# A change to a kernel

A Trainium2 kernel in raw Bass. Each change is traced through the code before it is run; then its result is given, and at the end why.

## The inputs

From the reference program:

~~~python
D_MODEL = 1024
BATCH = 1
SEQ = 256
DEPTH = 1
DEC_BATCH = 1
DEC_SEQ = 32
PAST_LEN = 256
CHUNK = 64
Q_BLOCK = 128
ATT_WIDTH = D_MODEL // 2
HEAD_DIM = 64
N_HEADS = ATT_WIDTH // HEAD_DIM
IDX_HEADS = 8
IDX_DIM = 64
TOPK_MAX = 256
POOL_WIDTH = D_MODEL - ATT_WIDTH
POOL_WINDOWS = (2, 4, 8, 16)
POOL_GROUPS = 4
POOL_GROUP_WIDTH = POOL_WIDTH // POOL_GROUPS
POOL_PAST = 15
N_EXPERTS = 32
TOP_K = 4
D_FF = D_MODEL
SWIGLU_LIMIT = 7.0
SWIGLU_ALPHA = 1.702
LN_EPS = 1e-5
DEEPNORM_ALPHA = (2 * DEPTH) ** 0.25
DEEPNORM_BETA = (8 * DEPTH) ** -0.25
Q_OFF = 0
K_OFF = Q_OFF + N_HEADS * HEAD_DIM
V_OFF = K_OFF + HEAD_DIM
QI_OFF = V_OFF + HEAD_DIM
KI_OFF = QI_OFF + IDX_HEADS * IDX_DIM
WI_OFF = KI_OFF + IDX_DIM
U_OFF = WI_OFF + IDX_HEADS
IN_COLS = U_OFF + POOL_WIDTH
kernel_name = "hymba_dsa_pool_moe_deepnorm_stream"
_drawn_inputs = setup_inputs
def setup_inputs(seed: int = 0) -> dict:
    key = jax.random.key(seed)
    ks = jax.random.split(key, 24)
    f32 = jnp.float32
    nrm = lambda k, shape: jax.random.normal(k, shape, f32)
    w_in = nrm(ks[7], (DEPTH, D_MODEL, IN_COLS)) * D_MODEL ** -0.5
    w_in = w_in.at[:, :, V_OFF:QI_OFF].multiply(DEEPNORM_BETA)
    return {
        'x_prompt': nrm(ks[0], (BATCH, SEQ, D_MODEL)),
        'x_sample': nrm(ks[1], (DEC_BATCH, DEC_SEQ, D_MODEL)),
        'cache_k': nrm(ks[2], (DEPTH, DEC_BATCH, PAST_LEN, HEAD_DIM)),
        'cache_v': nrm(ks[3], (DEPTH, DEC_BATCH, PAST_LEN, HEAD_DIM)),
        'cache_kidx': nrm(ks[4], (DEPTH, DEC_BATCH, PAST_LEN, IDX_DIM)),
        'state_pool': nrm(ks[5], (DEPTH, DEC_BATCH, POOL_PAST, POOL_WIDTH)),
        'ln0_g': 1.0 + 0.02 * nrm(ks[6], (D_MODEL,)),
        'ln0_b': 0.02 * nrm(ks[8], (D_MODEL,)),
        'w_in': w_in,
        'w_o': nrm(ks[9], (DEPTH, D_MODEL, D_MODEL)) * (D_MODEL ** -0.5) * DEEPNORM_BETA,
        'pool_w': nrm(ks[10], (DEPTH, POOL_GROUPS, POOL_GROUP_WIDTH, POOL_GROUP_WIDTH)) * POOL_GROUP_WIDTH ** -0.5,
        'pool_scale': 1.0 + 0.02 * nrm(ks[11], (DEPTH, POOL_WIDTH)),
        'ln1_g': 1.0 + 0.02 * nrm(ks[12], (DEPTH, D_MODEL)),
        'ln1_b': 0.02 * nrm(ks[13], (DEPTH, D_MODEL)),
        'w_router': nrm(ks[14], (DEPTH, D_MODEL, N_EXPERTS)) * D_MODEL ** -0.5,
        'b_router': 0.01 * nrm(ks[15], (DEPTH, N_EXPERTS)),
        'w1': nrm(ks[16], (DEPTH, N_EXPERTS, D_MODEL, 2 * D_FF)) * D_MODEL ** -0.5,
        'b1': 0.01 * nrm(ks[17], (DEPTH, N_EXPERTS, 2 * D_FF)),
        'w2': nrm(ks[18], (DEPTH, N_EXPERTS, D_FF, D_MODEL)) * (D_FF ** -0.5) * DEEPNORM_BETA,
        'b2': 0.01 * nrm(ks[19], (DEPTH, N_EXPERTS, D_MODEL)),
        'ln2_g': 1.0 + 0.02 * nrm(ks[20], (DEPTH, D_MODEL)),
        'ln2_b': 0.02 * nrm(ks[21], (DEPTH, D_MODEL)),
    }
def setup_inputs(seed=0):
    import zlib
    import numpy as np
    out = dict(_drawn_inputs(seed))
    spreads = {}
    factors = {'pool_scale': 3.45,
     'b_router': 3.426,
     'b1': 8.0,
     'b2': 8.0,
     'ln2_g': 2.946,
     'ln2_b': 2.749}
    for name, (base, spread) in spreads.items():
        noise = np.random.default_rng([zlib.crc32(name.encode()), seed]).standard_normal(out[name].shape)
        drawn = base * np.exp(spread * noise) if base else spread * noise
        out[name] = __import__('jax').numpy.asarray(drawn.astype(out[name].dtype))
    for name, factor in factors.items():
        out[name] = (out[name] * factor).astype(out[name].dtype)
    return out
~~~

## The kernel

This version passes the check below. Parts that the changes do not touch are left out, as marked.

~~~python
from contextlib import ExitStack
import concourse.bass as bass
from concourse import mybir
F32 = mybir.dt.float32
F32R = mybir.dt.float32r
BF16 = mybir.dt.bfloat16
I32 = mybir.dt.int32
ALU = mybir.AluOpType
ACT = mybir.ActivationFunctionType
AX = mybir.AxisListType.X
P = 128
CHUNK = 64
HEAD_DIM = 64
N_HEADS = 8
POOL_PAST = 15
WINDOWS = (2, 4, 8, 16)
TOP_K = 4
# ... lines 18 to 20 left out
RESIDUAL = 2.0 ** 0.25
HIDDEN_KEY = -1.0e30
TAKEN = -3.0e38
ROUND = 8388608.0
BLK = 64
def encoder_kernel(nc, ins, outs):
# ... lines 27 to 30 left out
    S, D = x_prompt.shape[1:]
    TS = x_sample.shape[1]
    PAST = cache_k.shape[2]
    NE = w_router.shape[2]
    F = w2.shape[2]
    IN = w_in.shape[2]
    KT = D // P
    TOK = S + TS
# ... lines 39 to 44 stand in the diff
    QI_OFF = K_OFF + 2 * HEAD_DIM
    KI_OFF = QI_OFF + N_HEADS * HEAD_DIM
    U_OFF = KI_OFF + HEAD_DIM + N_HEADS
    KW = HEAD_DIM + N_HEADS
# ... lines 49 to 51 left out
    SLOT = 2 * 2 * F
    NSLOT = 6
    WIDE_PAIR = 6
    MIX_W = D * TS // P
    UW = POOL_PAST + S + POOL_PAST + TS
    U_S = POOL_PAST + S
    with ExitStack() as ctx:
        def sb(name, shape, dt=F32):
            return ctx.enter_context(nc.sbuf_tensor(name, shape, dt))
        def sem(name):
            return ctx.enter_context(nc.semaphore(name))
        store = sb("store", [P, NSLOT * SLOT + KT * IN])
        area = store[:, 2 * SLOT:2 * SLOT + KT * IN]
        REST = 2 * SLOT + KT * IN
        def ring(s, n=1):
            at = s * SLOT if s < 2 else REST + (s - 2) * SLOT
# ... lines 68 to 70 left out
        rows = sb("rows", [P, NT, D])
        late = sb("late", [P, 2 * SLOT])
        kv_rows = sb("kv_rows", [P, NT, P + KW])
        b_router_sb = sb("b_router_sb", [P, NE])
# ... lines 75 to 77 left out
        ident = sb("ident", [P, P])
        ident_b = sb("ident_b", [P, P], BF16)
        iota_slot = sb("iota_slot", [P, (LAST_BLK + 1) * BLK])
        before = sb("before", [P, P], BF16)
        ones_b = sb("ones_b", [P, P], BF16)
# ... lines 83 to 88 left out
        stats = sb("stats", [P, NT, 2, 6])
# ... lines 90 to 93 left out
        logits = sb("logits", [P, NT, NE])
        top8 = sb("top8", [P, NT, 8])
        top_s = sb("top_s", [P, NT])
# ... lines 97 to 103 stand in the diff
        pass_no = sb("pass_no", [P, 1])
        pass_cols = sb("pass_cols", [P, 2])
        passes = sb("passes", [1, 2 * MAXP + 1], I32)
        w_o_sb = area[:, 0:KT * D].rearrange("p (k n) -> p k n", k=KT)
        sums_a = extra[:, 0:4 * UW].rearrange("p (g n) -> p g n", g=4)
        sums_b = extra[:, 4 * UW:8 * UW].rearrange("p (g n) -> p g n", g=4)
        bias_parts = area[0:3 * NE, KT * D:KT * D + 3 * F // 2].bitcast(BF16)
# ... lines 111 to 120 stand in the diff
            used[0] += n
            return base[:, at:at + n]
# ... lines 123 to 157 left out
        xT = carve(area, KT * BLK).rearrange("p (k s) -> p k s", k=KT)
        pick = carve(area, NT * BLK).bitcast(BF16).rearrange("p (t h s) -> p t h s", t=NT, h=2)
# ... lines 160 to 162 left out
        sig_sb = carve(area, F // 2)
        h_sb = carve(area, F // 2)
# ... lines 165 to 171 stand in the diff
        last_y = ring(1)[:, TOKP:TOKP + D // 2]
        ln2 = ring(0)[:, 0:2 * D].rearrange("p (i n) -> p i n", i=2)
        ps = ctx.enter_context(nc.psum_tensor("ps", [P, 8, 512], F32))
        ps_gu = ps[:, 0:2, :]
        ps_x = ps[:, 2, :].rearrange("p (k s) -> p k s", k=KT)
# ... lines 177 to 179 left out
        ps_g = ps[:, 7, 0:TOKP + 3]
        ps_pass = ps[0:1, 6, 0:2 * P].rearrange("p (i n) -> p i n", i=2)
# ... lines 182 to 187 left out
        const_ready = sem("const_ready")
# ... lines 189 to 213 left out
        var_ready = sem("var_ready")
        std_ready = sem("std_ready")
        ln_done = sem("ln_done")
# ... lines 217 to 242 left out
        att_ready = sem("att_ready")
        wo_ps = sem("wo_ps")
        h1T_ps = sem("h1T_ps")
        h1T_sb = sem("h1T_sb")
        router_ps = sem("router_ps")
        top_ready = sem("top_ready")
        top_exp = sem("top_exp")
        gates_ready = sem("gates_ready")
        prefix_ps = sem("prefix_ps")
        pass_cols_ready = sem("pass_cols_ready")
        pass_rows = sem("pass_rows")
        passes_ready = sem("passes_ready")
# ... lines 255 to 257 left out
        part_mid = sem("part_mid")
        acc_init = sem("acc_init")
# ... lines 260 to 267 stand in the diff
        x_rows = sem("x_rows")
        gx_ready = sem("gx_ready")
        x_gathered = sem("x_gathered")
        xT_ready = sem("xT_ready")
# ... lines 272 to 280 left out
        giveT_done = sem("giveT_done")
# ... lines 282 to 297 left out
        def col(e):
            return slice(e, e + 1) if isinstance(e, int) else bass.ds(e, 1)
        def expert_of(engine, p):
            engine.wait_ge(passes_ready, 1)
            return engine.value_load(passes[0:1, col(p)], min_val=0, max_val=NE - 1)
        def offset_of(engine, p):
            return engine.value_load(passes[0:1, col(p + MAXP)], min_val=0, max_val=LAST_BLK * BLK)
        def last_wide(engine):
            engine.wait_ge(count_ready, 1)
            return engine.value_load(passes[0:1, 2 * MAXP:2 * MAXP + 1], min_val=NE // 2 - 2, max_val=MAXP // 2 - 2)
# ... lines 308 to 316 left out
        order = [(KI_OFF, KW)] + [(QI_OFF + P * i, P) for i in range(4)] + [(K_OFF, P)] \
# ... lines 318 to 320 left out
        w_in_sb, at = [], 0
# ... lines 322 to 327 left out
        def feature(k):
            return slice(k // 4 * 512 + k % 4, (k // 4 + 1) * 512, 4)
        def spot(k):
            return k % 4 * 2 + k // 4
# ... lines 332 to 340 left out
        def _(sp):
# ... lines 342 to 381 left out
            for off, dram in ((0, k_sample), (HEAD_DIM, v_sample), (P, kidx_sample)):
                sp.dma_start(dram[0, 0], kv_rows[0:TS, 2, off:off + HEAD_DIM]).then_inc(rows_out, 16)
# ... lines 384 to 390 left out
            sp.dma_start(pool_sample[0, 0], last_u[TS:TS + POOL_PAST, :]).then_inc(rows_out, 16)
# ... lines 392 to 398 left out
            sp.wait_ge(att_ready, NT)
            sp.wait_ge(rows_out, 16 * 11)
            for h in range(2):
# ... lines 402 to 408 stand in the diff
                    (ring(0, 2), w_in_slot, slot_free)
                if wide:
                    sp.wait_ge(free[0], i + 1)
                    sp.wait_ge(free[1], i + 1)
                    sp.dma_start(base, w1_v[col(e), 0].rearrange("e p n -> p (e n)")).then_inc(ready[0], 16)
# ... lines 414 to 418 left out
            def fetch(dst, src, ready):
                sp.dma_start(dst, src.rearrange("e p n -> p (e n)")).then_inc(ready, 16)
            def third_even(i, e):
                sp.wait_ge(up_done, 2 * i + 2)
                fetch(ring(2), w1_part(col(e), 2), w_in_slot[2])
# ... lines 424 to 441 left out
            def in_order_of_release(i):
                even, odd, next_odd = (expert_of(sp, 2 * i + q) for q in (2, 1, 3))
                first_half(i, even, False, False)
                fourth_odd(i, odd)
# ... lines 446 to 453 stand in the diff
                if wide:
                    sp.wait_ge(slot_free[2], i + 1)
# ... lines 456 to 462 left out
            def in_order_of_use(i, wide, third=True):
                odd_rest(i, wide, third)
                even = expert_of(sp, 2 * i + 2)
# ... lines 466 to 474 left out
            end_wide = last_wide(sp)
# ... lines 476 to 546 left out
        def _(pe):
# ... lines 548 to 562 left out
            def keep_warm(n, bank=7):
                for _ in range(n):
                    mm(ps[:, bank, 0:P], ident[:, :], ident[:, :], start=True, stop=True)
# ... lines 566 to 646 left out
            def attend(t):
                t0, n, nk = tiles[t]
                nl = -(-nk // P)
                if t >= 1:
                    pe.wait_ge(att_ready, t)
# ... lines 652 to 666 left out
                for c in range(nl):
# ... lines 668 to 672 left out
                    pT = probsT[0:lw, c * N_HEADS * n:(c + 1) * N_HEADS * n].rearrange("p (k r n) -> p k r n", r=2, n=n)
                    for odd in range(2):
# ... lines 675 to 685 stand in the diff
                                  start=(start and k == ks[0]), stop=(stop and k == ks[-1]))
                if stop:
                    last.then_inc(wo_ps, 1)
# ... lines 689 to 703 left out
            pe.wait_ge(proj_sb, len(order))
# ... lines 705 to 710 left out
            att_ks, pool_ks = (0, 1, 2, 3), (4, 5, 6, 7)
            pe.wait_ge(w_o_in, 16)
            pe.wait_ge(att_ready, 1)
# ... lines 714 to 718 left out
            for g in range(4):
                if g >= 2:
                    pe.wait_ge(poolT_sb, g - 1)
                mm(ps[:, 4 + g % 2, 0:TOK], pool_w_sb[:, g, :], diffT[:, g, :],
                   start=True, stop=True).then_inc(poolmm_ps, 1)
# ... lines 724 to 735 stand in the diff
                    last = tr(dst, rows[0:n, t, j:D:KT], ident[0:n, 0:n])
                    if t < 2 and j % 4 == 3:
                        last.then_inc(h1T_ps, 1)
                if t == 2:
                    last.then_inc(h1T_ps, 1)
            def route(t, copies):
                t0, n, _ = tiles[t]
                pe.wait_ge(h1T_sb, copies)
                for j in range(KT):
# ... lines 745 to 790 stand in the diff
                    for part in range(3):
                        for g in range(2):
                            last = mm(ps[g * BLK:(g + 1) * BLK, 2, :], one[:, t, 0, :],
                                      rows_b[:, t, part, g * 512:(g + 1) * 512],
                                      start=(t == 0 and part == 0), stop=(t == NT - 1 and part == 2))
                last.then_inc(done, 1)
            def turn_x(ready, want, done):
                pe.wait_ge(ready, want)
                for c in range(4):
                    last = tr(ps[:, 2, c * P:(c + 1) * P], gx[:, c:512:4], ident[:, :])
# ... lines 801 to 813 stand in the diff
                    elif k == 4 and odd:
                        pe.wait_ge(w_in_extra, 16 * (i + 1))
                    elif k == 6 and not odd:
                        pe.wait_ge(w_in_slot[3], 16 * (i + 1))
                    elif k in (4, 6):
                        pe.wait_ge(w_in_slot[2], 16 * (e + 1))
                    w = w1_halves[odd][k // 4][:, k % 4]
                    for c in range(2):
                        for g in range(2):
                            last = mm(ps_gu[g * BLK:(g + 1) * BLK, c, :], x[:, spot(k), :], half_of(w, c, g),
                                      start=False, stop=(k == KT - 1))
                    if k in (1, 3):
                        last.then_inc((odd_free if odd else slot_free)[k // 2], 1)
# ... lines 827 to 835 stand in the diff
                    last = tr(ps_hT[:, c * P:(c + 1) * P], h_sb[:, c:512:4], ident[:, :])
                return last
# ... lines 838 to 865 left out
            def turn_pick(src, dst, gates_of, done):
                for t in range(NT):
                    mm(dst[:, t * P:(t + 1) * P], src[:, t].rearrange("p h s -> p (h s)"), ident_b[:, :],
                       start=True, stop=True)
                for t in range(NT):
                    last = mm(dst[:, TOKP:TOKP + 3], src[:, t].rearrange("p h s -> p (h s)"),
                              gate_b[:, :, t, gates_of], start=(t == 0), stop=(t == NT - 1))
                last.then_inc(done, 1)
            def combine(t, done, dst=ps_c):
                for g in range(2):
# ... lines 876 to 891 stand in the diff
                    combine(0, comb_done[0])
                    combine(2, comb_done[2], dst=ps_sum[2])
# ... lines 894 to 914 left out
                    add_last(0)
                    for t in (1, 2):
# ... lines 917 to 922 stand in the diff
                pe.wait_ge(split_ready, NT)
                gather_rows(pick, pick_ready, e + 2, x_rows, e)
# ... lines 925 to 929 left out
                down_products(e, 0, True)
                turn_x(gx_ready, e + 1, x_gathered)
# ... lines 932 to 938 stand in the diff
            def start_sum(t, e):
                n = tiles[t][1]
# ... lines 941 to 950 left out
                last.then_inc(sum_ps[t], 1)
            expert(2 * end_wide + 3, end_wide + 1, True, last=True)
# ... lines 953 to 966 stand in the diff
                             ps[:, banks[i], :].rearrange("p (j t) -> p j t", j=4)).then_inc(done, 1)
                    else:
                        copy(tokT[:, :, S:TOK],
                             ps[:, banks[i], 0:KT * TS].rearrange("p (j t) -> p j t", j=KT)).then_inc(done, 1)
# ... lines 971 to 1055 left out
            def probsT_copies(t):
# ... lines 1057 to 1059 left out
                for c in range(-(-nk // P)):
                    lw = min(P, nk - c * P)
                    for hg in range(2):
                        act.wait_ge(probsT_ps, groups[0] + 1)
                        at = (c * N_HEADS + 4 * hg) * n
# ... lines 1065 to 1067 left out
            def attended(t):
                t0, n, _ = tiles[t]
                act.wait_ge(pv_ps, t + 1)
                copy(attT[:, :, t0:t0 + n],
                     ps[:, 3, 0:4 * n].rearrange("p (k n) -> p k n", n=n)).then_inc(att_ready, 1)
# ... lines 1073 to 1086 left out
            act.wait_ge(lastu_ps, 1)
            copy(last_u[0:POOL_PAST, :], ps[0:POOL_PAST, 4, :])
# ... lines 1089 to 1112 stand in the diff
            for t in range(NT):
                copy(rows_b[:, t, 0, :], rows[:, t, :]).then_inc(part_high, 1)
            for t in range(NT):
                act.wait_ge(part_rest, t + 1)
                copy(rows_b[:, t, 1, :], rest_of[t]).then_inc(part_mid, 1)
            end = last_pass(act)
            def expert(e, last=False):
                if last:
                    act.wait_ge(giveT_done, e + 1)
# ... lines 1122 to 1162 left out
            nc.scalar.activation(rows[:, 0, :], rows[:, 0, :], ACT.Copy, scale=rstd[:, 0:1]).then_inc(scaled, 1)
# ... lines 1164 to 1170 left out
            act.dma_start(y_prompt[0, 0:P, :], rows[:, 0, :]).then_inc(final_out, 16)
            act.wait_ge(result[2], 1)
            act.dma_start(y_sample[0], rows[0:TS, 2, :]).then_inc(final_out, 16)
            act.wait_ge(final_out, 48)
        @block.vector
        def _(dve):
            v = nc.vector
            step = [0]
            def link(ins):
# ... lines 1180 to 1193 stand in the diff
            def variance(t, n, src):
                for q in range(2):
                    ins = v.bn_stats(stats[0:n, t, q, :], src[:, q * 512:(q + 1) * 512])
                link(ins)
                link(v.bn_aggr(moments[0:n, t, :], stats[0:n, t, :, :]))
                v.tensor_scalar(veps[0:n, t:t + 1], moments[0:n, t, 1:2], LN_EPS, None, ALU.add).then_inc(var_ready, 1)
            def factors(t, n, base):
                dve.wait_ge(std_ready, base + t + 1)
                link(v.reciprocal(rstd[0:n, t:t + 1], std[0:n, t:t + 1]))
                v.scalar_tensor_tensor(shift[0:n, t:t + 1], moments[0:n, t, 0:1], -1.0, rstd[0:n, t:t + 1],
                                       ALU.mult, ALU.mult).then_inc(norm_ready, 1)
# ... lines 1205 to 1209 left out
            for i in range(3):
                dve.wait_ge(tokT_ps, i + 1)
                t, q = i // 2, i % 2
                for j in range(4 * q, 4 * q + 4):
                    ins = v.tensor_scalar(tokT[:, j, t * P:(t + 1) * P], ps[:, i, (j % 4) * P:(j % 4 + 1) * P],
                                          ln0T[:, 0, j:j + 1], ln0T[:, 1, j:j + 1], ALU.mult, ALU.add)
                ins.then_inc(tokT_sb_v, 1)
            dve.wait_ge(tokT_ps, 5)
            for j in range(5, KT):
                ins = v.tensor_scalar(tokT[:, j, S:TOK], ps[:, 5, j * TS:(j + 1) * TS],
# ... lines 1220 to 1312 left out
            for g, w in enumerate(WINDOWS):
# ... lines 1314 to 1320 left out
                ins = v.scalar_tensor_tensor(diffT[:, g, S:TOK], s[:, g, U_S + POOL_PAST:UW], 1.0 / w,
                                             uext[:, g, U_S + POOL_PAST:UW], ALU.mult, ALU.subtract)
            ins.then_inc(pool_diff, 1)
            for hg in range(2):
                scale_probs(2, hg)
            for g in range(4):
                dve.wait_ge(poolmm_ps, g + 1)
                v.tensor_scalar(tokT[:, 4 + g, :], ps[:, 4 + g % 2, 0:TOK], pool_scale_sb[:, g:g + 1], None,
# ... lines 1329 to 1335 stand in the diff
                                                ps[:, 4 * t:4 * t + 2, :], ALU.mult, ALU.add))
                else:
                    for part in range(P // TS):
                        r = rows[0:TS, 2, part * MIX_W:(part + 1) * MIX_W]
                        ins = v.scalar_tensor_tensor(r, r, RESIDUAL, ps[part * TS:(part + 1) * TS, 2, 0:MIX_W],
# ... lines 1341 to 1346 stand in the diff
            dve.wait_ge(rows_out, 16 * 11)
# ... lines 1348 to 1377 stand in the diff
                return v.tensor_tensor(dst,
                                       slots.unsqueeze(1).unsqueeze(1).broadcast_to([P, n_tiles, 2, BLK]),
# ... lines 1380 to 1395 stand in the diff
            for b in range(2, LAST_BLK):
                link(v.scalar_tensor_tensor(n_more, count, float(b * BLK), n_more, ALU.is_gt, ALU.add))
            link(v.tensor_tensor_scan(incl, n_more, n_more, 0.0, ALU.add, ALU.bypass))
            half = earlier_of[0:1, 0:1]
            link(v.tensor_scalar(half, incl[0:1, NE - 1:NE], 0.5, 0.25, ALU.mult, ALU.add))
            link(v.tensor_scalar(half, half, ROUND, None, ALU.add))
            dve.wait_ge(const_ready, 8)
            link(v.tensor_scalar(passes[:, 2 * MAXP:2 * MAXP + 1], half, float(NE // 2 - 2) - ROUND, None, ALU.add))
            begun = earlier_of[:, 0:NE - 1]
            v.tensor_scalar(begun, incl[:, 0:NE - 1], pass_no[:, :], None, ALU.is_le).then_inc(count_ready, 1)
            dve.wait_ge(count_ready, 1)
            v.tensor_reduce(pass_cols[:, 0:1], begun, AX, ALU.add)
            link(v.tensor_tensor(n_more[:, 0:NE - 1], n_more[:, 0:NE - 1], begun, ALU.mult))
            link(v.tensor_reduce(pass_cols[:, 1:2], n_more[:, 0:NE - 1], AX, ALU.add))
# ... lines 1410 to 1427 stand in the diff
                dve.wait_ge(part_high, t + 1)
                v.tensor_tensor(rest_of[t], rows[:, t, :], rows_b[:, t, 0, :], ALU.subtract).then_inc(part_rest, 1)
# ... lines 1430 to 1436 stand in the diff
            dve.wait_ge(split_ready, 1)
            take_high(2)
            take_mid(1)
            dve.wait_ge(part_rest, 3)
            for t, (_, n, _) in enumerate(tiles):
                v.tensor_scalar(rows[0:n, t, :], rows[0:n, t, :], RESIDUAL, None, ALU.mult).then_inc(acc_init, 1)
# ... lines 1443 to 1445 left out
            def gated_low(e):
                for g in range(2):
                    r = slice(g * BLK, (g + 1) * BLK)
                    dve.wait_ge(y_high, 2 * e + 1 + g)
                    ins = v.scalar_tensor_tensor(y_sb[BLK:P, g * 512:(g + 1) * 512], ps_y[r, :], gcol[r, :],
                                                 y_sb[0:BLK, g * 512:(g + 1) * 512].bitcast(F32),
                                                 ALU.mult, ALU.subtract)
                ins.then_inc(y_ready, 1)
# ... lines 1454 to 1480 left out
            def expert(e, last=False):
                if not last:
                    dve.wait_ge(giveT_done, e + 1)
                    following = expert_of(dve, e + 1)
                    slots = iota_slot[:, bass.ds(offset_of(dve, e + 1), BLK)]
                    one_hot(pick, place[:, :, col(following)], slots).then_inc(pick_ready, 1)
                if last:
                    for q in range(2):
                        swiglu_half(q, e)
                    for t in range(NT):
                        accumulate(t, comb_done[t], e + 1, acc_done[t], src=ps_sum[t])
                    dve.wait_ge(slot_free[5], e + 1)
                    dve.wait_ge(last_give, 1)
                    v.tensor_scalar(last_y[BLK:P, :], ps_y[BLK:P, :], gcol[BLK:P, :], None, ALU.mult).then_inc(y_dve, 1)
                    return
                swiglu(up_done, gate_ready, sig_ready, up_ready, prod_ready, e + 1, h_ready)
                accumulate(0, comb_done[0], e + 1, acc_done[0])
                accumulate(1, comb_done[1], e + 1, acc_done[1])
                dve.wait_ge(slot_free[4], e + 1)
                select(col(following))
                accumulate(2, comb_done[2], e + 1, acc_done[2])
                gated_low(e)
# ... lines 1503 to 1538 left out
def kernel(**inputs):
# ... lines 1540 to 1544 left out
    arrays, ins, outs = {}, [], []
    for name in _INS:
        a = _np.ascontiguousarray(inputs[name])
        arrays[f"in_{name}_dram"] = a
        ins.append(nc.dram_tensor(f"in_{name}_dram", a.shape, _mybir.dt.from_np(a.dtype), kind="ExternalInput").ap())
    for i, shape in enumerate(_OUTS):
        outs.append(nc.dram_tensor(f"out_{i}_dram", shape, _mybir.dt.float32, kind="ExternalOutput").ap())
# ... lines 1552 to 1554 left out
~~~

## The check

Each version is built for the chip and then run in the instruction-level simulator with its race detector on. The run must end, and the outputs must be finite and agree with the reference within bounds. A version can fail by a data race, a semaphore race, a deadlock, NaN or inf, wrong values, a read of memory that it has not written, or a refusal by the build. The simulator fills memory that was never written with NaN and refuses most reads of bytes that still belong to an earlier tile.

## Change 1, to the kernel above

~~~diff
--- before.py
+++ after.py
@@ -39,6 +39,8 @@
     NT = 3
     TOKP = NT * P
     tiles = [(0, P, P), (P, P, 2 * P), (S, TS, PAST + TS)]
+    last_first = (0, 2, 1)
+    rank = [last_first.index(t) for t in range(NT)]
     topk = [min(256, S // 4)] * 2 + [min(256, (PAST + TS) // 4)]
     assert (S, TS, D, F, PAST, KT) == (2 * P, 32, 1024, 1024, 2 * P, 8)
     K_OFF = N_HEADS * HEAD_DIM
@@ -97,7 +99,8 @@
         top_r = sb("top_r", [P, NT])
         eps = sb("eps", [P, 1])
         chosen_b = sb("chosen_b", [P, NT, NE], BF16)
-        gate_b = sb("gate_b", [P, 3, NT, NE + 1], BF16)
+        gate_store = sb("gate_store", [P, 3 * NT * (NE + 1) + 1], BF16)
+        gate_b = gate_store[:, 0:3 * NT * (NE + 1)].rearrange("p (a t e) -> p a t e", a=3, t=NT)
         kv_flat = kv_rows[:, :, :].rearrange("p t n -> p (t n)")
         gate_w, place = (kv_flat[:, i * NT * (NE + 1):(i + 1) * NT * (NE + 1)].rearrange("p (t e) -> p t e", t=NT)
                          for i in range(2))
@@ -111,10 +114,11 @@
         assert KT * D + 3 * F // 2 <= KT * IN - SLOT
         GX = KT * BLK + NT * BLK
         flat = area[:, GX + F // 2:GX + 3 * F // 2]
-        shifted, kept, expo, weighed = (flat[:, i * NT * NE:(i + 1) * NT * NE].rearrange("p (t e) -> p t e", t=NT)
-                                        for i in range(4))
-        n_more, incl, earlier_of = (flat[:, (4 * NT + i) * NE:(4 * NT + i + 1) * NE] for i in range(3))
-        chosen = flat[:, (4 * NT + 3) * NE:(5 * NT + 3) * NE].rearrange("p (t e) -> p t e", t=NT)
+        expo, weighed = (flat[:, i * NT * NE:(i + 1) * NT * NE].rearrange("p (t e) -> p t e", t=NT)
+                         for i in range(2))
+        n_more, incl, earlier_of = (flat[:, (2 * NT + i) * NE:(2 * NT + i + 1) * NE] for i in range(3))
+        shifted = gate_store[:, :].bitcast(F32)[:, 0:NT * NE]\
+            .rearrange("p (t e) -> p t e", t=NT)
         used = [0]
         def carve(base, n):
             at = used[0]
@@ -165,7 +169,8 @@
         hT = carve(area, 4 * P).rearrange("p (c h s) -> p c h s", c=4, h=2)
         rows_b = carve(area, NT * 3 * D // 2).bitcast(BF16).rearrange("p (t a n) -> p t a n", t=NT, a=3)
         assert used[0] <= KT * D
-        pick0 = h_sb[:, 0:NT * 2 * BLK].rearrange("p (t h s) -> p t h s", t=NT, h=2)
+        pick0 = kv_flat[:, 2 * NT * (NE + 1):2 * NT * (NE + 1) + NT * 2 * BLK]\
+            .rearrange("p (t h s) -> p t h s", t=NT, h=2)
         gx = g_sb
         rest_of = [area[:, GX + i * F:GX + (i + 1) * F] for i in (0, 1, 0)]
         last_giveT = ring(1)[:, 0:TOKP]
@@ -260,8 +265,7 @@
         slot_free = [sem(f"slot_free{s}") for s in range(NSLOT)]
         sel_ready = sem("sel_ready")
         pick_first = sem("pick_first")
-        x_first = sem("x_first")
-        x_first_sb = sem("x_first_sb")
+        x_part = sem("x_part")
         pick_ready = sem("pick_ready")
         split_ready = sem("split_ready")
         gate_split = sem("gate_split")
@@ -402,7 +406,7 @@
                 sp.dma_start(ring(4 + h), w2_v[0, h]).then_inc(w_in_slot[4 + h], 16)
             sp.wait_ge(ln_done, 2 * NT)
             sp.dma_start(late[:, 0:SLOT], w1_part(1, 0)).then_inc(w_in_odd[0], 16)
-            sp.wait_ge(router_ps, 2)
+            sp.wait_ge(router_ps, NT)
             sp.dma_start(late[:, SLOT:2 * SLOT], w1_part(1, 1)).then_inc(w_in_odd[1], 16)
             def first_half(i, e, odd, wide):
                 base, ready, free = (late[:, :], w_in_odd, odd_free) if odd else \
@@ -446,8 +450,8 @@
                 fourth_even(i, even)
                 down(2 * i + 1, odd, False)
                 first_half(i, next_odd, True, False)
+                third_even(i, even)
                 third_odd(i + 1, next_odd)
-                third_even(i, even)
                 down(2 * i + 2, even, False)
             def odd_rest(i, wide, third=True):
                 odd = expert_of(sp, 2 * i + 1)
@@ -675,11 +679,11 @@
                         last = mm(ps[odd * HEAD_DIM:(odd + 1) * HEAD_DIM, 3, 0:4 * n].rearrange("p (k n) -> p k n", n=n),
                                   v, pT[:, :, odd, :], start=(c == 0), stop=(c == nl - 1))
                 last.then_inc(pv_ps, 1)
-            def mix(t, ks, start, stop):
+            def mix(t, ks, start, stop, only=None):
                 t0, n, _ = tiles[t]
                 w = 512 if t < 2 else MIX_W
                 for k in ks:
-                    for part in range(D // w):
+                    for part in range(D // w) if only is None else (only,):
                         dst = ps[0:n, 4 * t + part, :] if t < 2 else ps[part * TS:(part + 1) * TS, 2, 0:w]
                         mixed = attT if k < 4 else tokT
                         last = mm(dst, mixed[:, k, t0:t0 + n], w_o_sb[:, k, part * w:(part + 1) * w],
@@ -724,12 +728,9 @@
             pe.wait_ge(poolT_sb, 4)
             mix(0, pool_ks, False, True)
             attend(2)
-            mix(1, pool_ks, True, False)
-            pe.wait_ge(att_ready, 2)
-            mix(1, att_ks, False, True)
             def rows_to_ps(t, banks):
                 _, n, _ = tiles[t]
-                pe.wait_ge(ln_done, NT + t + 1)
+                pe.wait_ge(ln_done, NT + rank[t] + 1)
                 for j in range(KT):
                     dst = ps[:, banks[j // 4], (j % 4) * P:(j % 4) * P + n] if t < 2 \
                         else ps[:, banks[0], j * n:(j + 1) * n]
@@ -745,46 +746,50 @@
                     last = mm(ps[0:n, t // 2, t * NE:(t + 1) * NE], tokT[:, j, t0:t0 + n], w_router_sb[:, j, :],
                               start=(j == 0), stop=(j == KT - 1))
                 return last
-            rows_to_ps(0, (6, 7))
+            def gather_first(t, stop=False):
+                n = tiles[t][1]
+                for k in range(KT):
+                    last = mm(ps_x[:, spot(k), :], rows[0:n, t, feature(k)], pick0[0:n, t, 0, :],
+                              start=False, stop=(stop and k == KT - 1))
+                return last
             mix(2, pool_ks, True, False)
             pe.wait_ge(att_ready, 3)
             mix(2, att_ks, False, True)
-            route(0, 2)
+            mix(1, pool_ks, True, False, only=0)
+            mix(1, att_ks, False, True, only=0)
+            rows_to_ps(0, (6, 7))
+            mix(1, pool_ks[0:2], True, False, only=1)
+            route(0, 2).then_inc(router_ps, 1)
+            rows_to_ps(2, (3,))
+            mix(1, pool_ks[2:4], False, False, only=1)
+            route(2, 3).then_inc(router_ps, 1)
+            mix(1, att_ks[0:2], False, False, only=1)
+            pe.wait_ge(const_ready, 8)
+            pe.wait_ge(gates_ready, 2)
+            mm(ps[:, 6, 0:NE], before[:, :], chosen_b[:, 0, :], start=True, stop=True)
+            mm(ps[:, 6, NE:2 * NE], ones_b[:, :], chosen_b[:, 0, :], start=True, stop=False)
+            mm(ps[:, 6, NE:2 * NE], before[:, :], chosen_b[:, 2, :], start=False, stop=True).then_inc(prefix_ps, 1)
+            mix(1, att_ks[2:4], False, True, only=1)
+            mm(ps[:, 2, :], ident[64:P, :], rows[64:P, 2, 0:512], start=True, stop=False)
+            pe.wait_ge(pick_first, 1)
+            gather_first(0)
+            gather_first(2)
+            keep_warm(2)
             rows_to_ps(1, (4, 5))
-            keep_warm(4)
-            route(1, 4).then_inc(router_ps, 1)
-            keep_warm(7)
-            rows_to_ps(2, (3,))
-            keep_warm(4)
-            pe.wait_ge(const_ready, 8)
-            pe.wait_ge(gates_ready, 1)
-            for t in range(2):
-                for u in range(t + 1):
-                    last = mm(ps[:, 4, t * NE:(t + 1) * NE], ones_b[:, :] if u < t else before[:, :],
-                              chosen_b[:, u, :], start=(u == 0), stop=(u == t))
-            last.then_inc(prefix_ps, 1)
-            route(2, 5).then_inc(router_ps, 1)
             keep_warm(3)
-            pe.wait_ge(pick_first, 1)
-            def gather_first(t, stop):
-                for g in range(2):
-                    last = mm(ps[g * BLK:(g + 1) * BLK, 2, :], pick0[:, t, 0, :], rows[:, t, g * 512:(g + 1) * 512],
-                              start=(t == 0), stop=stop)
-                return last
-            gather_first(0, False)
-            gather_first(1, False)
-            pe.wait_ge(gates_ready, 2)
-            for u in range(NT):
-                mm(ps[:, 5, 0:NE], before[:, :] if u == 2 else ones_b[:, :], chosen_b[:, u, :],
-                   start=(u == 0), stop=(u == 2))
+            route(1, 5).then_inc(router_ps, 1)
+            keep_warm(5)
+            pe.wait_ge(gates_ready, 3)
+            for i, u in enumerate(last_first):
+                mm(ps[:, 5, 0:NE], before[:, :] if u == 1 else ones_b[:, :], chosen_b[:, u, :],
+                   start=(i == 0), stop=(i == 2))
             for u in range(NT):
                 total = mm(ps[:, 5, NE:2 * NE], ones_b[:, :], chosen_b[:, u, :],
                            start=(u == 0), stop=(u == 2))
             total.then_inc(prefix_ps, 1)
-            keep_warm(4)
+            keep_warm(3)
             pe.wait_ge(pick_ready, 1)
-            gather_first(2, True).then_inc(x_first, 1)
-            keep_warm(2)
+            gather_first(1, True).then_inc(x_gathered, 1)
             def gather_rows(one, ready, want, done, e):
                 pe.wait_ge(ready, want)
                 for t in range(NT):
@@ -801,13 +806,22 @@
                 last.then_inc(done, 1)
             def half_of(w, c, g):
                 return w[:, c * F:(c + 1) * F].rearrange("p (m g q) -> p m g q", g=2, q=4)[:, :, g, :]
-            def up_products(x, e, i, odd):
+            def rows_of_passes():
+                pe.wait_ge(pass_cols_ready, 1)
+                for i in range(2):
+                    last = mm(ps_pass[:, i, :], pass_cols[:, i:i + 1], ident[:, :], start=True, stop=True)
+                last.then_inc(pass_rows, 1)
+            def up_products(x, e, i, odd, first=False):
                 for c in range(2):
                     for g in range(2):
                         mm(ps_gu[g * BLK:(g + 1) * BLK, c, :], sel[:, :], half_of(bias_parts, c, g),
                            start=True, stop=False)
                 for k in range(KT):
-                    if k == 0:
+                    if first and k in (0, 2):
+                        pe.wait_ge(x_part, k // 2 + 1)
+                    elif first and k == 4:
+                        pe.wait_ge(xT_ready, 1)
+                    elif k == 0:
                         pe.wait_ge(xT_ready, e + 1)
                     if k in (0, 2):
                         pe.wait_ge((w_in_odd if odd else w_in_slot)[k // 2], 16 * (i + 1))
@@ -827,9 +841,11 @@
                     elif k == 5:
                         last.then_inc(extra_free if odd else slot_free[2], 1)
                     if k == 1:
+                        if first:
+                            rows_of_passes()
                         pe.wait_ge(gate_split, 1)
                         pe.wait_ge(giveT_ready, e + 1)
-                        turn_pick(pick, ps_g, col(expert_of(pe, e)), giveT_done)
+                        turn_pick(pick, ps_g, col(0) if first else col(expert_of(pe, e)), giveT_done)
                 last.then_inc(up_done, 1)
             def turn_h():
                 for c in range(4):
@@ -876,16 +892,10 @@
                     last = mm(dst[:, g, :], giveT[:, t * P:(t + 1) * P], y_sb[:, g * 512:(g + 1) * 512],
                               start=True, stop=True)
                 last.then_inc(done, 1)
-            end_wide = last_wide(pe)
-            turn_x(x_first_sb, 1, x_gathered)
-            pe.wait_ge(pass_cols_ready, 1)
-            for i in range(2):
-                last = mm(ps_pass[:, i, :], pass_cols[:, i:i + 1], ident[:, :], start=True, stop=True)
-            last.then_inc(pass_rows, 1)
             pe.wait_ge(bias_ready, 1)
-            def expert(e, i, odd, last=False):
+            def expert(e, i, odd, last=False, first=False):
                 pe.wait_ge(sel_ready, e + 1)
-                up_products(xT, e, i, odd)
+                up_products(xT, e, i, odd, first)
                 if last:
                     pe.wait_ge(y_ready, e + 1)
                     pe.wait_ge(giveT_ready, e + 1)
@@ -917,6 +927,8 @@
                         start_sum(t, e)
                         add_last(t)
                     return
+                if first:
+                    pe.wait_ge(passes_ready, 1)
                 pe.wait_ge(y_ready, e + 1)
                 pe.wait_ge(giveT_ready, e + 1)
                 combine(0, comb_done[0])
@@ -932,7 +944,10 @@
                 pe.wait_ge(acc_done[1], e + 1)
                 combine(2, comb_done[2])
                 down_products(e, 1, True)
-            with pe.Fori(0, end_wide + 1) as i:
+            expert(0, 0, False, first=True)
+            expert(1, 0, True)
+            end_wide = last_wide(pe)
+            with pe.Fori(1, end_wide + 1) as i:
                 expert(2 * i, i, False)
                 expert(2 * i + 1, i, True)
             expert(2 * end_wide + 2, end_wide + 1, False)
@@ -953,14 +968,14 @@
         @block.scalar
         def _(act):
             copy = nc.scalar.copy
-            def sqrt_of(base, ts=range(NT)):
+            def sqrt_of(base, ts=range(NT), order=range(NT)):
                 for t in ts:
                     n = tiles[t][1]
-                    act.wait_ge(var_ready, base + t + 1)
+                    act.wait_ge(var_ready, base + order[t] + 1)
                     nc.scalar.activation(std[0:n, t:t + 1], veps[0:n, t:t + 1], ACT.Sqrt).then_inc(std_ready, 1)
-            def tokT_copies(src, done, banks, parts=range(5)):
-                for i in parts:
-                    act.wait_ge(src, i + 1)
+            def tokT_copies(src, done, banks, parts, before=0):
+                for at, i in enumerate(parts):
+                    act.wait_ge(src, before + at + 1)
                     if i < 4:
                         t, q = i // 2, i % 2
                         copy(tokT[:, 4 * q:4 * q + 4, t * P:(t + 1) * P],
@@ -1089,24 +1104,24 @@
             copy(last_u[TS:TS + POOL_PAST, :], ps[0:POOL_PAST, 5, :]).then_inc(lastu_sb, 1)
             probsT_copies(2)
             attended(2)
-            sqrt_of(NT, (0,))
+            sqrt_of(NT, (0,), rank)
             h1T_banks = (6, 7, 4, 5, 3)
-            tokT_copies(h1T_ps, h1T_sb, h1T_banks, (0, 1))
-            sqrt_of(NT, (1,))
-            tokT_copies(h1T_ps, h1T_sb, h1T_banks, (2, 3))
-            sqrt_of(NT, (2,))
-            tokT_copies(h1T_ps, h1T_sb, h1T_banks, (4,))
-            act.wait_ge(top_ready, 2)
+            sqrt_of(NT, (2,), rank)
+            tokT_copies(h1T_ps, h1T_sb, h1T_banks, (0, 1), 0)
+            tokT_copies(h1T_ps, h1T_sb, h1T_banks, (4,), 2)
+            sqrt_of(NT, (1,), rank)
+            tokT_copies(h1T_ps, h1T_sb, h1T_banks, (2, 3), 3)
+            act.wait_ge(top_ready, NT)
             nc.scalar.activation(expo[:, :, :], shifted[:, :, :], ACT.Exp).then_inc(top_exp, 1)
             def gated_high(done):
                 for g in range(2):
                     r = slice(g * BLK, (g + 1) * BLK)
                     nc.scalar.activation(y_sb[0:BLK, g * 512:(g + 1) * 512], ps_y[r, :], ACT.Copy,
                                          scale=gcol[r, :]).then_inc(done, 1)
-            act.wait_ge(x_first, 1)
-            copy(gx, ps[:, 2, :]).then_inc(x_first_sb, 1)
             act.wait_ge(x_gathered, 1)
-            copy(xT, ps_x).then_inc(xT_ready, 1)
+            for a in (0, 4):
+                copy(xT[:, a:a + 4:2, :], ps_x[:, a:a + 4:2, :]).then_inc(x_part, 1)
+            copy(xT[:, 1:8:2, :], ps_x[:, 1:8:2, :]).then_inc(xT_ready, 1)
             act.wait_ge(pass_rows, 1)
             copy(passes[:, 0:2 * MAXP].rearrange("p (i n) -> p i n", i=2)[:, :, NE:MAXP], ps_pass[:, :, 0:MAXM])\
                 .then_inc(passes_ready, 1)
@@ -1180,14 +1195,14 @@
                 step[0] += 1
                 ins.then_inc(dve_step, 1)
                 dve.wait_ge(dve_step, step[0])
-            def layer_norm(t, n, src, base):
-                for q in range(2):
+            def layer_norm(t, n, src, base, qs=range(2)):
+                for q in qs:
                     ins = v.bn_stats(stats[0:n, t, q, :], src[:, q * 512:(q + 1) * 512])
                 link(ins)
                 link(v.bn_aggr(moments[0:n, t, :], stats[0:n, t, :, :]))
                 v.tensor_scalar(veps[0:n, t:t + 1], moments[0:n, t, 1:2], LN_EPS, None, ALU.add).then_inc(var_ready, 1)
                 link(v.scalar_tensor_tensor(src, src, moments[0:n, t, 0:1], lnb[0:n, 0, :], ALU.subtract, ALU.mult))
-                dve.wait_ge(std_ready, base + t + 1)
+                dve.wait_ge(std_ready, base + rank[t] + 1)
                 link(v.reciprocal(rstd[0:n, t:t + 1], std[0:n, t:t + 1]))
                 v.scalar_tensor_tensor(src, src, rstd[0:n, t:t + 1], lnb[0:n, 1, :], ALU.mult, ALU.add)\
                     .then_inc(ln_done, 1)
@@ -1329,7 +1344,7 @@
                                 ALU.mult).then_inc(poolT_sb, 1)
             def ln1(t):
                 _, n, _ = tiles[t]
-                dve.wait_ge(wo_ps, t + 1)
+                dve.wait_ge(wo_ps, rank[t] + 1)
                 if t < 2:
                     link(v.scalar_tensor_tensor(rows[:, t, :].rearrange("p (h n) -> p h n", h=2),
                                                 rows[:, t, :].rearrange("p (h n) -> p h n", h=2), RESIDUAL,
@@ -1341,6 +1356,10 @@
                                                      ALU.mult, ALU.add)
                     link(ins)
                 layer_norm(t, n, rows[0:n, t, :], NT)
+            def mixed_half(half):
+                dve.wait_ge(wo_ps, 3 + half)
+                r = rows[:, 1, half * 512:(half + 1) * 512]
+                link(v.scalar_tensor_tensor(r, r, RESIDUAL, ps[:, 4 + half, :], ALU.mult, ALU.add))
             dve.wait_ge(ln_done, NT)
             dve.wait_ge(ln_in[1], 32)
             ln1(0)
@@ -1348,30 +1367,24 @@
             v.memset(chosen_b[:, 2, :], 0.0)
             v.memset(gate_w[:, :, NE:NE + 1], 0.0)
             link(v.memset(place[:, :, NE:NE + 1], -1.0))
-            ln1(1)
             ln1(2)
-            link(v.memset(chosen[:, 2, :], 0.0))
-            def choose(ts, n):
-                tl = slice(ts[0], ts[-1] + 1)
-                dve.wait_ge(router_ps, ts[0] // 2 + 1)
-                at = ps[0:n, ts[0] // 2, ts[0] * NE:(ts[-1] + 1) * NE].rearrange("p (t e) -> p t e", t=len(ts))
-                link(v.tensor_tensor(logits[0:n, tl, :], at,
-                                     b_router_sb[0:n, :].unsqueeze(1).broadcast_to([n, len(ts), NE]), ALU.add))
-                for t in ts:
-                    ins = v.max(top8[:, t, :], logits[:, t, :])
-                link(ins)
-                v.tensor_tensor(shifted[:, tl, :], logits[:, tl, :],
-                                top8[:, tl, 0:1].broadcast_to([P, len(ts), NE]), ALU.subtract).then_inc(top_ready, 1)
-                link(v.memset(top8[:, tl, TOP_K:8], -TAKEN))
-                for t in ts:
-                    ins = v.match_replace(kept[:, t, :], top8[:, t, :], logits[:, t, :], TAKEN)
-                link(ins)
-                v.tensor_scalar(chosen_b[0:n, tl, :], kept[0:n, tl, :], TAKEN, None, ALU.is_equal)\
+            mixed_half(0)
+            v.bn_stats(stats[:, 1, 0, :], rows[:, 1, 0:512])
+            def choose(t):
+                n = tiles[t][1]
+                dve.wait_ge(router_ps, rank[t] + 1)
+                link(v.tensor_tensor(logits[0:n, t, :], ps[0:n, t // 2, t * NE:(t + 1) * NE], b_router_sb[0:n, :],
+                                     ALU.add))
+                link(v.max(top8[:, t, :], logits[:, t, :]))
+                v.tensor_tensor(shifted[:, t, :], logits[:, t, :],
+                                top8[:, t, 0:1].broadcast_to([P, NE]), ALU.subtract).then_inc(top_ready, 1)
+                link(v.memset(top8[:, t, TOP_K:8], -TAKEN))
+                link(v.match_replace(logits[:, t, :], top8[:, t, :], logits[:, t, :], TAKEN))
+                v.tensor_scalar(chosen_b[0:n, t, :], logits[0:n, t, :], TAKEN, None, ALU.is_equal)\
                     .then_inc(gates_ready, 1)
-                link(v.tensor_scalar(chosen[0:n, tl, :], kept[0:n, tl, :], TAKEN, None, ALU.is_equal))
             def put(tl, n_tl, earlier):
                 link(v.scalar_tensor_tensor(place[:, tl, 0:NE], earlier.rearrange("p (t e) -> p t e", t=n_tl), 1.0,
-                                            chosen[:, tl, :], ALU.add, ALU.mult))
+                                            chosen_b[:, tl, :], ALU.add, ALU.mult))
                 link(v.tensor_scalar(place[:, tl, 0:NE], place[:, tl, 0:NE], -1.0, None, ALU.add))
             first_slots = iota_slot[:, 0:BLK]
             def one_hot(dst, at, slots, n_tiles=NT):
@@ -1380,16 +1393,19 @@
                                        at.unsqueeze(3).broadcast_to([P, n_tiles, 2, BLK]), ALU.is_equal)
             def select(e):
                 v.tensor_copy(sel[:, :], same_exp[:, e].broadcast_to([3 * NE, BLK])).then_inc(sel_ready, 1)
-            choose((0, 1), P)
-            dve.wait_ge(gates_ready, 1)
+            choose(0)
+            choose(2)
+            dve.wait_ge(gates_ready, 2)
             dve.wait_ge(prefix_ps, 1)
-            put(slice(0, 2), 2, ps[:, 4, 0:2 * NE])
-            one_hot(pick0[:, 0:2], place[:, 0:2, 0:1], first_slots, 2).then_inc(pick_first, 1)
-            choose((2,), TS)
-            dve.wait_ge(gates_ready, 2)
+            put(slice(0, 3, 2), 2, ps[:, 6, 0:2 * NE])
+            one_hot(pick0[:, 0:3:2], place[:, 0:3:2, 0:1], first_slots, 2).then_inc(pick_first, 1)
+            mixed_half(1)
+            layer_norm(1, P, rows[:, 1, :], NT, (1,))
+            choose(1)
+            dve.wait_ge(gates_ready, 3)
             dve.wait_ge(prefix_ps, 2)
-            put(slice(2, 3), 1, ps[:, 5, 0:NE])
-            one_hot(pick0[:, 2:3], place[:, 2:3, 0:1], first_slots, 1).then_inc(pick_ready, 1)
+            put(slice(1, 2), 1, ps[:, 5, 0:NE])
+            one_hot(pick0[:, 1:2], place[:, 1:2, 0:1], first_slots, 1).then_inc(pick_ready, 1)
             select(slice(0, 1))
             count = ps[:, 5, NE:2 * NE]
             link(v.tensor_scalar(n_more, count, float(BLK), None, ALU.is_gt))
@@ -1410,18 +1426,19 @@
             link(v.tensor_scalar(pass_cols[:, 1:2], pass_cols[:, 1:2], pass_no[:, :], -float(BLK), ALU.subtract, ALU.mult))
             v.tensor_scalar(pass_cols[:, 1:2], pass_cols[:, 1:2], float(BLK), None, ALU.add).then_inc(pass_cols_ready, 1)
             dve.wait_ge(top_exp, 1)
-            link(v.tensor_tensor(weighed[:, :, :], expo[:, :, :], chosen[:, :, :], ALU.mult))
+            link(v.tensor_tensor(weighed[:, :, :], expo[:, :, :], chosen_b[:, :, :], ALU.mult))
             link(v.tensor_reduce(top_s[:, :], weighed[:, :, :], AX, ALU.add))
             link(v.tensor_scalar(top_s[:, :], top_s[:, :], 1.0, None, ALU.max))
             link(v.reciprocal(top_r[:, :], top_s[:, :]))
             v.tensor_tensor(gate_w[:, :, 0:NE], weighed[:, :, :],
                             top_r[:, :].unsqueeze(2).broadcast_to([P, NT, NE]), ALU.mult).then_inc(gates_ready, 1)
-            dve.wait_ge(gates_ready, 3)
+            dve.wait_ge(gates_ready, 4)
             link(v.tensor_copy(pick, pick0))
             link(v.tensor_copy(gate_b[:, 0], gate_w[:, :, :]))
             link(v.tensor_tensor(gate_w[:, :, :], gate_w[:, :, :], gate_b[:, 0], ALU.subtract))
             link(v.tensor_copy(gate_b[:, 1], gate_w[:, :, :]))
             v.tensor_tensor(gate_b[:, 2], gate_w[:, :, :], gate_b[:, 1], ALU.subtract).then_inc(gate_split, 1)
+            dve.wait_ge(x_gathered, 1)
             v.tensor_scalar(giveT[:, :], rows[:, 0, 0:TOKP], 0.0, None, ALU.mult).then_inc(giveT_ready, 1)
             v.tensor_scalar(y_sb[:, :], rows[:, 0, :], 0.0, None, ALU.mult).then_inc(y_ready, 1)
             def take_high(t):
@@ -1430,7 +1447,6 @@
             def take_mid(t):
                 dve.wait_ge(part_mid, t + 1)
                 v.tensor_tensor(rows_b[:, t, 2, :], rest_of[t], rows_b[:, t, 1, :], ALU.subtract).then_inc(split_ready, 1)
-            dve.wait_ge(x_gathered, 1)
             take_high(0)
             take_high(1)
             take_mid(0)
~~~

### Trace

1. The hunks in order.
- `last_first = (0, 2, 1)` gives `rank` = [0, 2, 1].
- `gate_store` (298 bf16) backs `gate_b`, and `shifted` is an fp32 view of it.
- `flat` loses `shifted`, `kept` and `chosen`.
- `pick0` moves into `kv_flat`.
- `x_first` and `x_first_sb` become `x_part`.
- SP waits `router_ps` NT, and `third_even`/`third_odd` swap.
- `mix` gains `only`.
- PE: tile order 0, 2, 1, prefixes in banks 6 and 5, a gather straight into bank 2, pass rows inside the first expert, passes 0 and 1 unrolled.
- ACT: `rank` order in `sqrt_of`, offsets in `tokT_copies`, three copies of xT.
- DVE: `layer_norm(qs)`, `mixed_half`, per-tile `choose`, `chosen_b` for `chosen`, gates_ready 4, and the `x_gathered` wait moved up.

2. Sizes. `kv_flat` holds 3*(128+72) = 600 floats. `gate_w` and `place` take 198, and `pick0` takes 198..581, which fits. `gate_store` has 298 bf16 = 149 floats; `shifted` uses 96, and `gate_b` uses 297 bf16. The smaller `flat` stays inside F = 1024.

3. Does anything write the area while `w_o_sb` is still read? `w_o_sb` covers area 0..8191, and the last `mix(1, att_ks[2:4], ..., only=1)` now runs after choose(0) may have begun. `choose` writes `logits`, `top8`, `shifted` (gate_store) and `chosen_b`; `put` writes `place` in kv_flat; `one_hot` writes `pick0` in kv_flat. None is in area. `expo` is written after `act.wait_ge(top_ready, NT)`, which follows choose(1). That needs route(1), hence all of mix(1). `n_more` comes after prefix_ps 2. The overlay is clear.

4. Is kv_flat free? DVE passed `rows_out` 176, and the `pick0` writes follow route(0), issued on PE after attend(2). TensorE completes matmuls in order, so attention reads are over.

5. wo_ps: mix(0) gives 1, mix(2) gives 2, mix(1, only=0) gives 3, only=1 gives 4. DVE waits rank+1 = 1 for tile 0, 2 for tile 2, then 3 and 4 in `mixed_half`. The start flag is set once per bank: k=4 for bank 4, and k=4 of `pool_ks[0:2]` for bank 5. The interleaved products touch banks 6, 7, 0, 3, 1, never 5, so no start clears bank 5 in mid group. Prefix in bank 6 is separate as well.

6. var/std/ln counts. DVE layer norms run 0, 2, 1, and var reaches 4, 5, 6. ACT waits NT+rank+1 = 4, 5, then 6. DVE waits std 4, 5, 6. PE waits ln_done 4, 5, 6. ACT does sqrt for tile 2 before waiting on h1T, so ln1(2) is not held by PE. No cycle here.

7. h1T. PE increments 2 (tile 0), 1 (tile 2), 2 (tile 1). ACT waits 1, 2; then 2+0+1 = 3 with bank 3; then 4, 5 with banks 4, 5. Routes wait 2, 3, 5. Copies of tile 0 write tokT columns 0:128, while the remaining mix(1) products read 128:256. Tile 2's columns were last read by mix(2), already before. Disjoint.

8. Bank conflicts.
- mix(2) writes bank 2 right after attend(2). The bank's earlier users are in lines left out; attend's closing product consumes `probsT`, so the copies it needs are finished.
- mix(1, only=0) uses bank 4 after `poolT_sb` 4.
- rows_to_ps(1) reuses banks 4 and 5 after ln_done 6, past both `mixed_half` reads.
- route(1) rewrites bank 0 after choose(0), since ln_done 6 follows it on DVE.
- Prefix in bank 6 follows h1T_sb 2.
- The bank 2 clearing product follows ln_done 5, after ln1(2)'s read.

9. The clearing product: `ident[64:P, :]` against `rows[64:P, 2, 0:512]`, start=True. The operands span K=64 from partition 64 on both sides. Output partitions 0..63 get 0, and 64..127 get rows[64:128, 2]. Those rows must be zero. Their fill is in lines left out. The old gather multiplied all 128 partitions of tile 2, so they are written and finite, but that alone does not prove zero. Unresolved, and it is the main value risk. The bits are set on all 512 columns, so later start=False products add, as the Trainium skill's PSUM page states.

10. Gather layout. The old transpose put feature g*512+c+4q at column block c*2+g. `feature(k)` starts at k//4*512 + k%4 with step 4, and `spot(k)` = k%4*2+k//4. For k=5: feature 513+4q, spot 3. It agrees. The output is [128 features, 64 slots], the layout xT wants. Tile 2 uses K=32, tiles 0 and 1 K=128, all in one accumulation in program order.

11. Slot numbering. Tile 0 uses `before`; tile 2 uses ones*tile0 + before*tile2; tile 1 uses ones*(0, 2) + before*tile1. The order 0, 2, 1 gives each chosen token a unique slot. `put(slice(0, 3, 2), 2, ps[:, 6, 0:2*NE])` takes columns 0:32 for tile 0 and 32:64 for tile 2. The second group's start in bank 6 clears bits of a finished group only.

12. choose in place. `match_replace` overwrites `logits` while an unlinked `shifted` instruction read it. The linked memset between them was issued later and waited for on the FIFO engine, so the read is past. `chosen_b` for rows 32.. of tile 2 stays 0 from the memset, so place is -1 there. gates_ready reaches 1, 2, 3, then 4 for gate_w, and the waits are 2, 2, 3, 3, 4. `gate_b` overwrites `shifted` only after `top_exp`.

13. `stats[:, 1, 0]` is written by an unlinked bn_stats and read by bn_aggr many linked instructions later. Both halves of rows 1 are mixed before normalising.

14. xT parts. ACT copies spots 0, 2, then 4, 6, then the odd ones. PE k=0, 1 read spots 0, 2; k=2, 3 read 4, 6; k=4..7 read 1, 3, 5, 7. The waits at k=0, 2, 4 match.

15. Pass rows. ACT waits pass_rows after xT; PE gives it at k==1, needing only x_part 1, slot 0's weights and pass_cols_ready. DVE reaches giveT_ready after `x_gathered`, which PE incremented before the expert. gate_split precedes it. `col(0)` is expert 0, matching `place[..., 0:1]` and `select(slice(0, 1))`. `passes_ready` is waited for before combine, guarding bank 6. No cycle.

16. Unrolling: counts for e=0, 1 equal the loop's i=0 trip; Fori starts at 1 and `end_wide` is at least 14. x_gathered, xT_ready and pick_ready still begin with one increment. After the SP swap, third_even's up_done 2i+2 needs only loads issued earlier, among them fourth_odd. Whether an unseen line waits on wo_ps 3 or calls `tokT_copies` with the old default cannot be told.

17. Weighing: no printed line yields a fault. The riskiest access is the read of `rows[64:P, 2]` as a zero source, supported only by its earlier use as padding; the moved `expo` is closed by `act.wait_ge(top_ready, NT)`. A pass is forecast, with wrong values the next likeliest result.

Verdict before the run: it passes the check (chance of passing: 80 in 100).

### Result

The version passed the check.

## Why change 1 passed

A near version failed with a data race:

~~~text
PsumBankConflict: PSUM bank conflict (core 0): PE WRITE(ps) and the earlier Activation READ(ps) both use PSUM bank 6, partitions 0-31, and nothing orders them: the earlier instruction is Activation instruction #116 and engine PE is only synchronized with Activation instructions through #115.
Prior Instruction I-2393 : ACT TensorCopy wait:S[pass_rows]>=1 out=[dt.int32@passes_set+32:[[105, 1], [52, 2], [1, 20]]] in=[dt.float32@ps_set+3072:[[4096, 1], [128, 2], [1, 20]]]  update:S[passes_ready]++1
[cut]
~~~

From that version to this one:

~~~diff
--- before.py
+++ after.py
@@ -928,4 +928,6 @@
                         add_last(t)
                     return
+                if first:
+                    pe.wait_ge(passes_ready, 1)
                 pe.wait_ge(y_ready, e + 1)
                 pe.wait_ge(giveT_ready, e + 1)
~~~

The riskiest spot is PSUM bank 6, which holds `ps_pass = ps[0:1, 6, 0:2 * P]`. The change moves the pass-row products into the first expert through `rows_of_passes()`. It also replaces expert 0's `col(expert_of(pe, e))` with `col(0)`. `expert_of` contains `engine.wait_ge(passes_ready, 1)`, so the old call also made PE wait until ACT had copied `ps_pass` into `passes`. With `col(0)` that order is gone, although the value itself is right.

The passing version restores it with `if first: pe.wait_ge(passes_ready, 1)`, placed before `combine(0, comb_done[0])`. The near version differs only by lacking those two lines. Its message names ACT instruction #116, I-2393, the TensorCopy that reads `ps` at byte 3072*4 (bank 6) and increments `passes_ready`, against an unordered PE write to bank 6. The PE instruction is not named. The first `combine` is likely, since the wait stands just before it, but the definition of `ps_c` is left out.

The rule comes from the message and from the Trainium skill's PSUM page: two engines on one bank and quadrant need an order, whatever the columns. The page adds that hardware does not stall but raises an error and can return wrong data. The near version on a chip: not run.

The trace in hindsight. Step 15 decided it: it says "`passes_ready` is waited for before combine, guarding bank 6", which is the line the near version lacks. It did not say that `expert_of` had supplied that wait before, and step 17 ranked another access as riskiest.

False in step 15: pass_rows "needing only x_part 1, slot 0's weights and pass_cols_ready". PE also passes `pe.wait_ge(bias_ready, 1)` and `pe.wait_ge(sel_ready, e + 1)` first.

Steps 8, 9 and 16 left doubts on unprinted lines: bank 2's earlier users, the zero fill of `rows[64:P, 2]`, and stray waits or callers. The pass settles for the simulator that these cause no detected race, hang or error beyond the bounds. It says nothing about the chip.

To carry over. When a register-loaded index is replaced by a constant in an unrolled first trip, check what else the removed load's semaphore wait ordered, here a PSUM read in a bank that PE writes again later.
